# A change to a kernel

A Trainium2 kernel in Tile. Each change is traced through the code before it is run; then its result is given, and at the end why.

## The inputs

From the reference program:

~~~python
D_MODEL = 2048
BATCH = 1
SEQ = 256
DEPTH = 1
HEAD_DIM = 128
DIFF_HEADS = D_MODEL // 512
DIFF_V_DIM = 2 * HEAD_DIM
FOX_HEADS = D_MODEL // 256
Q_BLOCK = 128
ROPE_THETA = 10000.0
N_GROUPS = 4
EXPERTS_PER_GROUP = 8
N_EXPERTS = N_GROUPS * EXPERTS_PER_GROUP
TOP_K = 2
EXPERT_FF = D_MODEL // 4
MOE_BLOCK = 128
LN_EPS = 1e-5
DEEPNORM_ALPHA = (2 * DEPTH) ** 0.25
DEEPNORM_BETA = (8 * DEPTH) ** -0.25
DIFF_QK_COLS = DIFF_HEADS * 2 * HEAD_DIM
DIFF_V_COLS = DIFF_HEADS * DIFF_V_DIM
FOX_QK_COLS = FOX_HEADS * HEAD_DIM
FOX_V_COLS = FOX_HEADS * HEAD_DIM
GATE_COLS = 2 * D_MODEL
IN_SIZES = (DIFF_QK_COLS, DIFF_QK_COLS, DIFF_V_COLS, FOX_QK_COLS, FOX_QK_COLS, FOX_V_COLS, FOX_HEADS, GATE_COLS)
IN_COLS = sum(IN_SIZES)
IN_SPLITS = tuple(np.cumsum(IN_SIZES)[:-1].tolist())
VALUE_SEGMENTS = (2, 5)
kernel_name = "hybrid_diffattn_fox_hmoe_deepnorm"
~~~

The reference program's inputs, by name, type and shape:

~~~text
x: float32 [1, 256, 2048]
w_in: float32 [1, 2048, 10248]
b_forget: float32 [1, 8]
lam_q1: float32 [1, 128]
lam_k1: float32 [1, 128]
lam_q2: float32 [1, 128]
lam_k2: float32 [1, 128]
diff_norm_g: float32 [1, 4, 256]
w_proj_diff: float32 [1, 1024, 2048]
w_proj_fox: float32 [1, 1024, 2048]
w_out: float32 [1, 2048, 2048]
ln1_g: float32 [1, 2048]
ln1_b: float32 [1, 2048]
w_router_group: float32 [1, 2048, 4]
b_router_group: float32 [1, 4]
w_router_expert: float32 [1, 4, 2048, 8]
b_router_expert: float32 [1, 4, 8]
w_gate: float32 [1, 32, 2048, 512]
w_up: float32 [1, 32, 2048, 512]
w_down: float32 [1, 32, 512, 2048]
ln2_g: float32 [1, 2048]
ln2_b: float32 [1, 2048]
~~~

## The kernel

This version passes the check below. Parts that the changes do not touch are left out, as marked.

~~~python
import math
from collections import deque
from contextlib import ExitStack
import numpy as np
import concourse.bacc as bacc
import concourse.bass as bass
import concourse.tile as tile
from concourse import mybir
from concourse.bass_utils import run_bass_kernel_spmd
F32 = mybir.dt.float32
F32R = mybir.dt.float32r
BF = mybir.dt.bfloat16
I32 = mybir.dt.int32
AF = mybir.ActivationFunctionType
ALU = mybir.AluOpType
AX = mybir.AxisListType
PSUM = bass.MemoryType.PSUM
P = 128
S = 256
D = 2048
KD = D // P
HD = 128
IN_COLS = 10248
NE = 32
FF = 512
CAP = 64
MAXOV = 7
EPS = 1e-5
# ... lines 29 to 41 stand in the diff
    i = np.arange(P)
    c[:, C_ID:C_ID + P] = np.eye(P)
    c[:, C_TRI:C_TRI + P] = i[:, None] <= i[None, :]
    c[:, C_ONE:C_ONE + P] = 1.0
    c[:, C_IO1:C_IO1 + CAP] = 1 + np.arange(CAP)
# ... lines 47 to 52 stand in the diff
    ang = np.arange(S, dtype=np.float32)[:, None] * inv.astype(np.float32)[None, :]
    cos, sin = np.cos(ang).astype(np.float32), np.sin(ang).astype(np.float32)
    for t in range(2):
        q = slice(t * P, t * P + P)
        r[:, R_COS + t * P:R_COS + t * P + P] = np.concatenate([cos[q], cos[q]], 1)
        r[:, R_SIN + t * P:R_SIN + t * P + P] = np.concatenate([-sin[q], sin[q]], 1)
    return c, r
def bcast(ap, n):
    return bass.AP(tensor=ap.tensor, offset=ap.offset, ap=[[0, P], [1, n]])
class Fill:
    def __init__(self, width, apart):
        self.now, self.wait, self.live, self.width, self.apart, self.age = deque(), deque(), [], width, apart, 0
    def urgent(self, gen):
        self.now.append(gen)
    def add(self, gen):
        self.wait.append(gen)
# ... lines 69 to 75 left out
    def step_now(self):
        if self.now and not self._step(self.now[0]):
            self.now.popleft()
    def step_tasks(self):
        self.age += 1
        if self.wait and (not self.live or len(self.live) < self.width and self.age >= self.apart):
            self.live.append(self.wait.popleft())
            self.age = 0
        self.live = [g for g in self.live if self._step(g)]
# ... lines 85 to 95 left out
            self.step()
class Layer:
# ... lines 98 to 104 stand in the diff
        return self.small(*args, pool=self.tmpx, **kw)
    def rsqrt(self, v):
        self.nc.gpsimd.tensor_tensor(v, v, self.mhalf[:, :v.shape[-1]], op=ALU.pow)
        return v
    def stream(self, segs, lead, first):
# ... lines 110 to 119 stand in the diff
                else:
                    for j, m in ((0, 1), (1, 1), (2, 2)):
# ... lines 122 to 124 left out
        def split(t, src, n):
            nc.scalar.activation(t[:, 0, :, :n], src, AF.Copy)
            nc.vector.tensor_sub(t[:, 1, :, :n], src, t[:, 0, :, :n].bitcast(F32))
        def prep(h):
            i, j = divmod(h, 2)
# ... lines 130 to 136 stand in the diff
                        s["ahead"](k0 + 2 * j)
                    split(t, raws[i][:, 2 * j:2 * j + 2, :n], n)
                else:
                    for k in (0, 1) if j == 0 else (None,):
                        c = slice(0, 2) if k is None else slice(k, k + 1)
# ... lines 142 to 147 left out
        for i, (s, k0) in enumerate(plist):
            n, K = s["n"], s["K"]
            if k0 == 0:
                if s.get("before"):
                    s["before"]()
                s["ps"] = [self.pj.tile([P, 512], F32, name="pj", tag="pj", bufs=4) for _ in range(2)]
            if s.get("need"):
                s["need"](k0)
            for j in range(2):
                h = 2 * i + j
# ... lines 158 to 165 stand in the diff
                mm = nc.tensor.matmul
                ks = [(kk, k0 + 2 * j + kk, *s["lhs"](k0 + 2 * j + kk), slice(tt * P, tt * P + P), s["ps"][tt][:, :n]) for tt in range(2) for kk in range(2)]
# ... lines 168 to 184 left out
                if s.get("after"):
# ... lines 186 to 189 left out
            raws.pop(i)
    def load_x(self, k, m):
        (self.nc.sync if k > 3 else self.nc.scalar).dma_start(self.xn[k // 8][:, k % 8:k % 8 + m], self.a["xT"][:, k:k + m])
    def split_x(self, k, m=2):
        nc = self.nc
        c = slice(k % 8, k % 8 + m)
        x, h = self.xn[k // 8][:, c], self.xTh[k // 8][:, c]
        nc.scalar.activation(h, x, AF.Copy)
        nc.vector.tensor_sub(self.xTl[k // 8][:, c], x, h.bitcast(F32))
    def warm(self, n):
        o = self.at()
        for _ in range(n):
            self.nc.tensor.matmul(o[:, :2 * P], self.zero[:, :P], self.zero, start=True, stop=True)
    def x_lhs(self, k):
        return self.xTh[k // 8][:, k % 8], self.xTl[k // 8][:, k % 8]
    def at(self):
        return self.ps.tile([P, 512], F32, name="at", tag="at", bufs=3)
    def heads_task(self, rows, dst, h0, scale):
        nc = self.nc
        tr = None
        for t in range(3):
            if tr is not None:
                nc.scalar.activation(dst[:, h0:h0 + 4, (t - 1) * P:t * P], tr.rearrange("p (h d) -> p h d", h=4), AF.Copy, scale=scale)
            if t < 2:
                tr = self.at()
                for j in range(4):
                    nc.tensor.transpose(tr[:, j * P:(j + 1) * P], rows[t][:, j], self.ident)
                yield
    def rope_task(self, ps, dst, c, scale):
        nc = self.nc
        rot = []
        for t in range(2):
# ... lines 222 to 227 left out
            nc.vector.tensor_tensor(a, v, cos[:, None, :].to_broadcast([P, 4, HD]), op=ALU.mult)
# ... lines 229 to 234 left out
    def plain_task(self, ps, dst, c, scale):
        nc = self.nc
        rows = []
# ... lines 238 to 266 left out
    def diff_task(self, h, t):
# ... lines 268 to 292 left out
        of = self.att([P, S], "of", bufs=2)
        ss = self.att([P, 1], "ss", bufs=2)
        v = self.att([P, 1], "rv", bufs=2)
        nc.scalar.activation(of, o, AF.Square, accum_out=ss)
# ... lines 297 to 408 left out
    def mix_task(self, ps, n, which):
# ... lines 410 to 419 left out
        if which == 1:
            tr = None
            for t in range(3):
                yield
                if tr is not None:
                    k = 4 * n % 8
                    v = tr.rearrange("p (k q) -> p k q", k=4)
                    hi = self.mTh[n // 2][:, k:k + 4, (t - 1) * P:t * P]
                    nc.scalar.activation(hi, v, AF.Copy)
                    nc.vector.tensor_sub(self.mTl[n // 2][:, k:k + 4, (t - 1) * P:t * P], v, hi.bitcast(F32))
# ... lines 430 to 433 left out
    def router_prep(self):
# ... lines 435 to 437 left out
        for i in range(2):
            for j in (1, 0):
                m = self.small([P, 8, 36], "dg", bufs=1)
                nc.vector.tensor_tensor(m, w[:, 8 * i:8 * i + 8], b[:, j, 8 * i:8 * i + 8, None].to_broadcast([P, 8, 36]), op=ALU.mult)
                nc.vector.tensor_reduce(s[:, i, j], m.rearrange("p k e -> p e k"), axis=AX.X, op=ALU.add)
# ... lines 443 to 452 left out
    def load_xr(self, n):
        self.xr[n] = []
        for t in range(2):
            xr = self.small([P, 512], "sg", bufs=4)
            self.nc.sync.dma_start(xr, self.a["x"][0][t * P:(t + 1) * P, n * 512:(n + 1) * 512])
            self.xr[n].append(xr)
    def resid_task(self, ps, n):
# ... lines 460 to 462 left out
        for t in range(2):
            yield
            nc.vector.scalar_tensor_tensor(r[t], r[t], ALPHA, ps[t], op0=ALU.mult, op1=ALU.add)
# ... lines 466 to 476 left out
        for t in range(2):
            for k in range(4 * n, 4 * n + 4):
                nc.tensor.matmul(self.lg[:, t], rT[:, t, k % 4], self.gw[:, k], start=k + t == 0, stop=k + t == KD)
        for t in range(2 if n < 3 else 0):
            nc.scalar.activation(self.r_quarter(t, n), r[t].rearrange("p (c k) -> p k c", k=4), AF.Copy)
        if n < 2:
            self.load_xr(n + 2)
# ... lines 484 to 500 stand in the diff
        self.lam = self.small([P, 1], "lam", bufs=1)
        self.lamv = self.small([P, 4], "lamin", bufs=1)
        self.lnT = self.small([P, 2, KD], "lnT", bufs=1)
# ... lines 504 to 508 left out
        def lead(i):
            if i in (1, 2, 3):
                self.load_x(4 * i, 4)
            if i == 5:
                nc.sync.dma_start(self.rope, a["rope"])
                nc.sync.dma_start(self.cst, a["consts"])
            if i == 9:
                nc.sync.dma_start(self.dg, bcast(a["diff_norm_g"][0], 1024))
                nc.sync.dma_start(self.bf, bcast(a["b_forget"][0], 8))
# ... lines 518 to 523 left out
        def seg(w, n, K, lhs, done, **kw):
            segs.append(dict(w=w, n=n, K=K, lhs=lhs, done=done, **kw))
        def x_after(k):
            if k == KD - 2:
                nc.vector.tensor_copy(self.identb, self.ident)
                nc.vector.tensor_copy(self.maskb, self.rope[:, R_MASK:R_MASK + P])
        for c in range(2):
            seg(w5[c], 512, KD, self.x_lhs, lambda ps, c=c: fill.urgent(self.rope_task(ps, self.dq, c, SCALE)), ahead=self.split_x if c == 0 else None, after=x_after if c == 1 else None)
        for c in range(2):
            seg(w5[2 + c], 512, KD, self.x_lhs, lambda ps, c=c: fill.urgent(self.rope_task(ps, self.dk, c, 1.0)))
        for c in range(2):
# ... lines 535 to 543 stand in the diff
                for h in range(4):
                    for t in range(2):
# ... lines 546 to 550 left out
        for c in range(2):
            seg(w5[6 + c], 512, KD, self.x_lhs, lambda ps, c=c: fq_done(ps, c), before=start_fox if c == 0 else None)
        for c in range(2):
            seg(w5[8 + c], 512, KD, self.x_lhs, lambda ps, c=c: fill.urgent(self.plain_task(ps, self.fk, c, 1.0)))
        for c in range(3):
# ... lines 556 to 579 stand in the diff
            seg(w5[10 + n], 512, KD, self.x_lhs, lambda ps, n=n: fill.urgent(self.gate_task(ps, n, 0)))
            seg(wpd[n], 512, 8, lambda k: (self.ofh[:, k], self.ofl[:, k]),
                lambda ps, n=n: fill.urgent(self.mix_task(ps, n, 0)), before=start_u if n == 0 else None)
        for n in range(4):
            seg(w5[14 + n], 512, KD, self.x_lhs, lambda ps, n=n: fill.urgent(self.gate_task(ps, n, 1)), extra=ahead)
# ... lines 585 to 600 stand in the diff
                need=o_need if n == 0 else None, extra=o_extra)
        self.stream(segs, lead, first)
# ... lines 603 to 610 stand in the diff
    @staticmethod
    def late(e):
        if e < NE // 2 or e == NE - 1:
            return e - 3 if e % 2 and e > 1 else None
# ... lines 615 to 626 stand in the diff
                return
            src = next(self.src, None)
# ... lines 629 to 640 stand in the diff
        self.free.extend(self.used)
        self.used.clear()
# ... lines 643 to 652 stand in the diff
        self.norm = keep.tile([P, 2, 2], F32, name="norm")
        self.nbs = keep.tile([P, 2], F32, name="nbs")
# ... lines 655 to 662 left out
        L = self.small([P, 2, 36], "L", bufs=1)
        for t in range(2):
            nc.vector.scalar_tensor_tensor(L[:, t], self.gsum, nmu[:, t:t + 1], self.lg[:, t], op0=ALU.mult, op1=ALU.add)
        self.io1 = self.cst[:, C_IO1:C_IO1 + CAP]
        for t in range(2):
            nc.vector.scalar_tensor_tensor(L[:, t], L[:, t], rstd[:, t:t + 1], self.bsum, op0=ALU.mult, op1=ALU.add)
        self.q1 = keep.tile([P, 2, NE], F32, name="q1")
# ... lines 670 to 672 left out
    def norm_rows(self, t, n):
        nc = self.nc
        k = slice(4 * n, 4 * n + 4)
# ... lines 676 to 678 left out
        else:
            nc.scalar.activation(r, r, AF.Identity, scale=s, bias=b)
            nc.scalar.activation(self.rh[t][:, k], r, AF.Copy)
    def low_rows(self, t, n):
        k = slice(4 * n, 4 * n + 4)
        self.nc.vector.tensor_sub(self.rl[t][:, k], self.r_quarter(t, n), self.rh[t][:, k].bitcast(F32))
    def routing(self, L):
        nc, keep, small = self.nc, self.keep, self.small
# ... lines 687 to 691 left out
        nc.vector.tensor_reduce(gmax, L[:, :, 0:4], axis=AX.X, op=ALU.max)
        for t in range(2):
            nc.vector.scalar_tensor_tensor(r[:, t], L[:, t, 0:4], gmax[:, t:t + 1], self.cst[:, C_REV4:C_REV4 + 4], op0=ALU.is_equal, op1=ALU.mult)
        nc.vector.tensor_reduce(f, r, axis=AX.X, op=ALU.max)
        for t in range(2):
            nc.vector.tensor_scalar(pen[:, t], r[:, t], f[:, t:t + 1], -3.0e38, op0=ALU.is_lt, op1=ALU.mult)
        nc.vector.tensor_tensor(sel, L[:, :, 4:36].rearrange("p t (g e) -> p t g e", g=4), pen[:, :, :, None].to_broadcast([P, 2, 4, 8]), op=ALU.add)
        sel = sel.rearrange("p t g e -> p t (g e)")
        v = small([P, 2, 8], "v", bufs=1)
        key = small([P, 2, NE], "key", bufs=1)
        top = small([P, 2, 8], "top", bufs=1)
        M = small([P, 2, NE], "M", BF, bufs=1)
        E = [keep.tile([P, 2, NE], F32, name=f"E{i}") for i in range(2)]
        for t in range(2):
            nc.vector.max(v[:, t], sel[:, t])
        for t in range(2):
            nc.vector.scalar_tensor_tensor(key[:, t], sel[:, t], v[:, t, 1:2], self.cst[:, C_REV:C_REV + NE], op0=ALU.is_ge, op1=ALU.mult)
# ... lines 709 to 733 left out
    def choice_weights(self):
        nc, keep = self.nc, self.keep
# ... lines 736 to 741 left out
        nc.vector.tensor_reduce(gs, self.eg, axis=AX.X, op=ALU.add)
# ... lines 743 to 758 left out
    def gather(self, oh, xs, k, m=2, both=False):
# ... lines 760 to 774 left out
        at = self.flip = 1 - self.flip
# ... lines 776 to 806 left out
    def up(self, lhs, piece, release, hooks=()):
# ... lines 808 to 823 left out
    def room(self, name, shape):
# ... lines 825 to 838 left out
    def down(self, hs, piece, release, pT, cols, after=lambda i, t, c: None, first=False, inside=()):
        nc = self.nc
        def add(i, c, t, yh, yl):
# ... lines 842 to 844 left out
            a = self.acc[t][:, c]
# ... lines 846 to 849 left out
            self.after.append(lambda: after(i, t, c))
        for i, c in enumerate(cols):
# ... lines 852 to 855 left out
            else:
                w = [piece() for _ in hs]
            Y = self.ps.tile([P, 512], F32, name="Y", tag="Y", bufs=2)[:, :n]
            for k in range(4):
                for f in dict(inside).get((i, k), ()):
# ... lines 861 to 863 left out
                for j in range(2):
                    nc.tensor.matmul(Y[j * CAP:(j + 1) * CAP], hs[j % len(hs)][:, k], w[j % len(hs)][:, k * n:(k + 1) * n], start=k == 0, stop=k == 3)
# ... lines 866 to 870 left out
            for t in range(2):
                self.pend.append(lambda i=i, c=c, t=t, y=y: add(i, c, t, y[:, 0], y[:, 1]))
    def flush(self, n=1):
        for _ in range(n):
            if self.pend:
                self.pend.popleft()()
    def flush_after(self):
        while self.after:
            self.after.popleft()()
    def row(self, i):
        o = self.pt()
        self.nc.tensor.matmul(o, self.ident[:16, i:i + 1].to_broadcast([16, P]), self.rows, start=True, stop=True)
        return o
    def residual(self, n):
        nc = self.nc
        g, b = self.row(n), self.row(4 + n)
        for t in range(2):
            k = slice(4 * n, 4 * n + 4)
            v = self.work[:, t * 512:t * 512 + 512]
            a = self.acc[t][:, n * 512:(n + 1) * 512]
            nc.vector.tensor_tensor(v.rearrange("p (c k) -> p k c", k=4), self.rh[t][:, k].bitcast(F32), self.rl[t][:, k].bitcast(F32), op=ALU.add)
# ... lines 892 to 894 left out
    def moe(self):
        nc = self.nc
        self.slot, self.todo, self.after = {}, deque(), deque()
        pop = self.free.popleft
        groups = [(e, 4) for e in range(0, NE, 4)]
        nxt, rel = self.next_piece, self.release
        self.scratch = self.small([P, 1792], "scratch", bufs=1)
# ... lines 902 to 917 stand in the diff
            for n in (2, 3):
# ... lines 919 to 931 stand in the diff
                for k in range(0, KD - 4, 2):
                    hooks[k + (k == 0)].append(lambda k=k, oh=oh, xs=xs: self.gather(oh, xs, k + 4, both=k > 0))
                hooks[1].append(later)
# ... lines 935 to 937 left out
                hooks[12].append(lambda: self.todo.extend(weights()))
            else:
                hooks[2].append(lambda: self.flush(2))
                for k in (1, 3, 4):
                    hooks[k].append(lambda: self.todo and self.todo.popleft()())
                hooks[6].append(lambda e=e - 1, Gs=Gs: h.__setitem__(e % 3, self.act(Gs, f"h{e % 3}", self.slot[e][0])))
            if last:
                m = groups[g + 1]
                noh = self.places(*m)
                nxs = new_xs()
# ... lines 948 to 961 stand in the diff
            if last:
                for k in range(8, KD, 2):
                    self.gather(noh, nxs, k)
                self.todo.extend(self.spread(noh, *m))
                g, xs = g + 1, nxs
            f = self.late(e)
            if f is not None:
                inside = {(0, 2): [lambda Gs=Gs: h.__setitem__(f % 3, self.act(Gs, "wr1", self.slot[NE - 1][0]))]} if e == NE - 1 else {}
                hs = [h[f % 3], h[(f + 1) % 3]]
                self.down(hs, nxt, rel, self.slot[f][1], QUARTERS, first=f == 0, inside=inside)
            if e == 28:
                self.ln2_rows()
        self.tail([h[(NE - 2) % 3], h[(NE - 1) % 3]])
    def overflow_tables(self):
        nc, keep, small = self.nc, self.keep, self.small
        c = self.pt()
        for t in range(2):
            for i, E in enumerate((self.E0, self.E1)):
                nc.tensor.matmul(c[:NE, 0:1], E[:, t], self.ones[:, 0:1], start=t + i == 0, stop=t + i == 2)
        n = small([NE, 1], "ovn", bufs=1)
        nb = small([NE, 1], "ovb", bufs=1)
        nc.vector.tensor_copy(n, c[:NE, 0:1])
        nc.vector.tensor_scalar(nb, n, float(CAP), None, op0=ALU.is_gt)
        for i in (2, 3):
            nc.vector.scalar_tensor_tensor(nb, n, float(CAP * i), nb, op0=ALU.is_gt, op1=ALU.add)
        c = self.pt()[:, :2 * NE].rearrange("p (t e) -> p t e", t=2)
        nbb = nb[:, 0:1].to_broadcast([NE, P])
        nc.tensor.matmul(c[:, 0], nbb, self.cst[:NE, C_TRI:C_TRI + NE], start=True, stop=True)
        nc.tensor.matmul(c[:, 1], nbb, self.cst[:NE, C_ID:C_ID + NE], start=True, stop=True)
        room = self.room("Gs", [P, 512])
        end, q, m = (room[:, 64 * i:64 * i + 64].rearrange("p (t e) -> p t e", t=2) for i in range(3))
        base = room[:, 192:192 + NE]
        cmp = room[0:1, 256:512].rearrange("p (i e) -> p i e", i=8)
        nc.vector.tensor_copy(end, c)
        nc.vector.tensor_tensor(base, end[:, 0], end[:, 1], op=ALU.subtract)
        nc.vector.scalar_tensor_tensor(q, base[:, None, :].to_broadcast([P, 2, NE]), float(CAP), self.q1, op0=ALU.mult, op1=ALU.add)
        nc.vector.tensor_scalar(q, q, float(CAP), None, op0=ALU.subtract)
        nc.vector.scalar_tensor_tensor(q, self.q1, float(CAP), q, op0=ALU.is_gt, op1=ALU.mult)
        self.ov = keep.tile([P, 2, 2], F32, name="ov")
        for s, E in enumerate((self.E0, self.E1)):
            nc.vector.tensor_tensor(m, E, q, op=ALU.mult)
            nc.vector.tensor_reduce(self.ov[:, s], m, axis=AX.X, op=ALU.add)
# ... lines 1004 to 1033 stand in the diff
            p0 = self.room("sil", [P, 2, 2 * CAP]).rearrange("p s (t c) -> p s t c", t=2)
            nc.vector.memset(pv, 0.0)
            for t in range(2):
                for s in range(2):
                    nc.vector.tensor_scalar(p0[:, s, t], self.io1, self.ov[:, s, t:t + 1], None, op0=ALU.is_equal)
                    nc.vector.scalar_tensor_tensor(pv[:, t, 0], p0[:, s, t], self.w[:, s, t:t + 1], pv[:, t, 0], op0=ALU.mult, op1=ALU.add)
                nc.vector.tensor_tensor(oh[:, t, 0], p0[:, 0, t], p0[:, 1, t], op=ALU.add)
# ... lines 1041 to 1047 stand in the diff
            self.weigh(pv, wr)
            pT = self.turned(oh, 0, 2)
            Gs = self.up(lambda k: xs[:, k, :CAP], lambda: next(src), lambda: None)
            h = self.act(Gs, "h0", wr[:, :CAP])
            self.down([h], lambda: next(src), lambda: None, pT[:, 0], QUARTERS)
            self.flush(2)
            for t in range(2):
                for i, c in enumerate(LAST):
                    nc.vector.bn_stats(self.stats[:, t, i], self.acc[t][:, c])
# ... lines 1057 to 1070 stand in the diff
            self.flush()
            self.flush_after()
        self.ln2()
        self.overflow()
    def ln2(self):
# ... lines 1076 to 1086 left out
        turned = self.res[1].rearrange("p (k q) -> p k q", k=8)
        x = self.res[2].rearrange("p (t c) -> p t c", t=2)
        for n in range(2):
            c = slice(n * 512, n * 512 + 512)
            for t in range(2):
                nc.scalar.activation(x[:, t, c], self.acc[t][:, c], AF.Identity, scale=rstd[:, t:t + 1], bias=nbs[:, t:t + 1])
# ... lines 1093 to 1101 left out
        for n in range(2):
            for t in range(2):
                r = self.res[0][:, n * 1024 + t * 512:n * 1024 + (t + 1) * 512]
                nc.vector.scalar_tensor_tensor(r, self.acc[t][:, 1024 + n * 512:1536 + n * 512], nmu[:, t:t + 1], self.gb2[:, 0, n], op0=ALU.add, op1=ALU.mult)
                nc.vector.scalar_tensor_tensor(r, r, rstd[:, t:t + 1], self.gb2[:, 1, n], op0=ALU.mult, op1=ALU.add)
        for n in range(2):
            for t in range(2):
                nc.sync.dma_start(self.out["out"][t * P:(t + 1) * P, n * 512:(n + 1) * 512], self.res[0][:, n * 1024 + t * 512:n * 1024 + (t + 1) * 512])
            for k in (4 * n, 4 * n + 2):
                nc.sync.dma_start(self.out["outT"][:, k:k + 2], turned[:, k:k + 2])
def build(nc, tc, a, out, stop=None):
    L = Layer(nc, tc, a, out, stop)
    with ExitStack() as ctx:
        L.pool = lambda name, ctx=ctx, **kw: ctx.enter_context(tc.tile_pool(name=name, bufs=1, reuse_waits="tile", **kw))
        L.keep, L.big = L.pool("keep"), L.pool("big")
        ctx.enter_context(tc.manual_schedule())
        L.src, L.wq, L.free, L.used, L.pf, L.spare, L.turn, L.scratch, L.flip, L.pend = L.order(), deque(), deque(), deque(), 0, 0, 0, None, 0, deque()
        L.cst = L.keep.tile([P, C_ALL], F32, name="cst")
        L.mhalf = L.keep.tile([P, 2], F32, name="mhalf")
        nc.vector.memset(L.mhalf, -0.5)
        L.scratr = L.keep.tile([P, 1536], F32R, name="scratr")
        L.dram = L.pool("dram", ctx, space=bass.MemoryType.DRAM)
        L.lnK = L.keep.tile([P, 2, KD], F32, name="lnK")
        L.lnP = L.keep.tile([P, 2, KD], F32, name="lnP")
        with ExitStack() as first:
            L.tmp = L.pool("tmpa", first, side="right")
            L.pj, L.ps = L.pool("psp", first, space=PSUM), L.pool("psa", first, space=PSUM)
            with ExitStack() as att:
                L.tmpx = L.pool("tmpx", att)
                after = att.pop_all()
            def swap_pools():
                after.close()
                L.extra = L.pool("extra", ctx)
            L.swap_pools = swap_pools
            L.gsum = L.tmp.tile([P, 36], F32, name="gsum")
            L.bsum = L.tmp.tile([P, 36], F32, name="bsum")
            L.stats = L.tmp.tile([P, 2, 4, 6], F32, name="stats")
            L.trib = L.tmp.tile([P, 2 * P], BF, name="trib")
            L.lg = L.ps.tile([P, 2, 36], F32, name="lg")
            L.rope = L.tmpx.tile([P, R_ALL], F32, name="rope")
            L.zero = L.tmp.tile([P, 2 * P], BF, name="zero")
            L.identb = L.tmpx.tile([P, P], BF, name="identb")
            L.maskb = L.tmpx.tile([P, P], BF, name="maskb")
# ... lines 1145 to 1165 stand in the diff
    a["w_in3"] = packed(w_in[:, 5120:6152], 344)
# ... lines 1167 to 1174 stand in the diff
    a["ln1_kp"] = np.ascontiguousarray(gb.reshape(2, KD, P).transpose(2, 0, 1))
    a["ln2_kp"] = np.ascontiguousarray(np.stack([f("ln2_g")[0], f("ln2_b")[0]]).reshape(2, KD, P).transpose(2, 0, 1))
    a["ln1_pk"] = np.ascontiguousarray(gb.reshape(2, 4, P, 4).transpose(2, 0, 1, 3).reshape(P, 2, KD))
    return a
def kernel(**inputs):
    arrays = inputs_of(inputs)
    nc = bacc.Bacc("TRN2", target_bir_lowering=False, num_devices=1, dynamic_dma_scratch_size=1024)
    a = {n: nc.dram_tensor(n, v.shape, mybir.dt.from_np(v.dtype), kind="ExternalInput").ap() for n, v in arrays.items()}
    out = {n: nc.dram_tensor(n, v, F32, kind="ExternalOutput").ap() for n, v in (("out", (S, D // 2)), ("outT", (P, 8, S)))}
    with tile.TileContext(nc) as tc:
        build(nc, tc, a, out)
    res = run_bass_kernel_spmd(nc, [arrays], core_ids=[0])
    first = res.results[0]["outT"].transpose(2, 1, 0).reshape(S, D // 2)
    return np.concatenate([first, res.results[0]["out"]], 1).reshape(1, S, D)
~~~

## The check

Each version is built for the chip and then run in the instruction-level simulator with its race detector on. The run must end, and the outputs must be finite and agree with the reference within bounds. A version can fail by a data race, a semaphore race, a deadlock, NaN or inf, wrong values, a read of memory that it has not written, or a refusal by the build. The simulator fills memory that was never written with NaN and refuses most reads of bytes that still belong to an earlier tile. Tile gives a tile its slot at its first write; tiles of one tag take their slots in the order in which the code first writes them, while other ready work may be reordered; a deadlock over slots is found when the kernel is built. The race detector takes semaphore waits and drains, with what follows from them, as order. Queue order serves between TensorE's matmuls and transposes, except in the row-tile case below; on another engine it does not order a compute instruction's write after an earlier compute instruction's read, whatever the distance. It also counts as data races, when nothing orders them, two engines on one PSUM bank and 32-partition quadrant, reads included; two matmuls from different row tiles of one tiling mode into one bank and quadrant; and two Pool instructions in which different Q7 cores both read or both write the same 16 partitions, the cores being counted from each operand's start partition. A wait on an engine's compute instruction covers its earlier compute instructions. Most reads of SBUF or PSUM bytes last written under another tensor's name are refused, padding included.

## Change 1, to the kernel above

~~~diff
--- before.py
+++ after.py
@@ -29,13 +29,13 @@
 QUARTERS = [slice(0, 512), slice(512, 1024), slice(1024, 1536), slice(1536, 2048)]
 LAST = [slice(0, 256), slice(256, 768), slice(768, 1280), slice(1280, 1792), slice(1792, 2048)]
 SCRATCH = {"Gs": 0, "sil": 0, "w1e": 1024, "st": 256, "h0": 512, "h1": 768, "h2": 1024, "wr0": 1280, "wr1": 1536}
-EXTRA = ("ex0", "ex1", "ex2", "ex3", "ex4")
+EXTRA = ("ex0", "ex1", "ex2")
 ALPHA = 2.0 ** 0.25
 LAM_INIT = 0.8 - 0.6 * math.exp(-0.3 * 0)
 SCALE = HD ** -0.5
 NEG = -1.0e30
 C_ID, C_TRI, C_ONE, C_IO1 = 0, 128, 256, 384
-C_REV4, C_REV, C_IO8, C_ALL = 448, 452, 484, 492
+C_REV4, C_REV, C_IO8, C_INC, C_ALL = 448, 452, 484, 492, 524
 R_COS, R_SIN, R_MASK, R_ALL = 0, 256, 512, 640
 def shape_constants():
     c = np.zeros((P, C_ALL), np.float32)
@@ -47,6 +47,7 @@
     c[:, C_REV4:C_REV4 + 4] = 4 - np.arange(4)
     c[:, C_REV:C_REV + NE] = (NE - np.arange(NE)) / 64
     c[:, C_IO8:C_IO8 + 8] = np.arange(8)
+    c[:, C_INC:C_INC + NE] = np.where(np.arange(NE) % 2, 1023, 1)
     r = np.zeros((P, R_ALL), np.float32)
     r[:, R_MASK:R_MASK + P] = np.where(i[None, :] <= i[:, None], 0.0, NEG)
     inv = np.float32(10000.0) ** (-np.arange(0, HD, 2, dtype=np.float32) / np.float32(HD))
@@ -98,7 +99,10 @@
     def __init__(self, nc, tc, a, out, stop=None):
         self.nc, self.tc, self.a, self.out, self.stop = nc, tc, a, out, stop
     def big_tile(self, tag, shape, dtype, name=None):
-        return (self.last if tag in EXTRA[3:] else self.extra if tag in EXTRA else self.big).tile(shape, dtype, tag=tag, name=name or tag, bufs=1)
+        return (self.last if tag == EXTRA[1] else self.extra if tag in EXTRA else self.big).tile(shape, dtype, tag=tag, name=name or tag, bufs=1)
+    def two(self, tag, shape, dtype, name=None):
+        t = self.big_tile(tag, [P, 2, 2048], dtype, name)
+        return [t[:, i] if len(shape) == 1 else t[:, i].rearrange("p (a b) -> p a b", b=shape[1]) for i in range(2)]
     def small(self, shape, name, dtype=F32, bufs=None, pool=None):
         return (pool or self.tmp).tile(shape, dtype, name=name, tag=name, **({"bufs": bufs} if bufs else {}))
     def att(self, *args, **kw):
@@ -110,10 +114,13 @@
         nc = self.nc
         plist = [(s, k0) for s in segs for k0 in range(0, s["K"], 4)]
         raws, hls = {}, {}
+        ww, wh, hl = self.two("ww", [4, 512], F32), self.two("wh", [2048], F32), self.two("hl", [2048], F32R)
+        raw_room = [ww[1], wh[0].rearrange("p (k c) -> p k c", k=4), ww[0]]
+        hl_room = [v.rearrange("p (a b c) -> p a b c", a=2, b=2) for v in (*hl, wh[1].bitcast(F32R))]
         def load(i):
             if i < len(plist):
                 s, k0 = plist[i]
-                r = self.big_tile(f"w{i % 3}", [P, 4, 512], F32, name="raw")
+                r = raw_room[i % 3]
                 if i:
                     lead(i)
                     nc.sync.dma_start(r[:, :, :s["n"]], s["w"][k0 // 4])
@@ -130,7 +137,7 @@
             if i < len(plist):
                 s, k0 = plist[i]
                 n = s["n"]
-                t = self.big_tile(f"hl{h % 3}", [P, 2, 2, 512], F32R, name="hl")
+                t = hl_room[h % 3]
                 hls[h] = t
                 if i:
                     if s.get("ahead"):
@@ -158,8 +165,9 @@
                 prep(h + 2)
                 if j == 0:
                     load(i + 3)
-                    if i + 3 >= len(plist):
-                        self.free.append(f"w{i % 3}")
+                    if i + 2 == len(plist):
+                        assert i % 3 == 0
+                        self.free.append("ww")
                     if s.get("extra"):
                         s["extra"]()
                 t = hls.pop(h)
@@ -484,17 +492,15 @@
     def phase_a(self):
         nc, a = self.nc, self.a
         w5, w3 = a["w_in5"], a["w_in3"]
-        B = self.big_tile
+        B = self.two
         self.fill = fill = Fill(2, 5)
         self.sg, self.xr, self.ck = {}, {}, {}
         self.ident = self.cst[:, C_ID:C_ID + P]
         self.ones = self.cst[:, C_ONE:C_ONE + P]
-        self.xn = [B(g, [P, 8, S], F32, name="xn") for g in ("fq", "fk")]
-        self.xTh = [B(f"xTh{i}", [P, 8, S], F32R) for i in range(2)]
-        self.xTl = [B(f"xTl{i}", [P, 8, S], F32R) for i in range(2)]
-        self.dq = B("dq", [P, 8, S], F32)
-        self.dk = B("dk", [P, 8, S], F32)
-        self.dv = B("dv", [P, 2, 1024], F32)
+        self.xn = B("fqk", [8, S], F32, name="xn")
+        self.xTh, self.xTl = B("xTh", [8, S], F32R), B("xTl", [8, S], F32R)
+        self.dq, self.dk = B("dqk", [8, S], F32)
+        self.dv, self.fv = B("dfv", [2, 1024], F32)
         self.dg = self.small([P, 1024], "dg", bufs=1)
         self.bf = self.small([P, 8], "bf", bufs=1)
         self.br = self.small([P, 36], "br", bufs=1)
@@ -535,9 +541,8 @@
             seg(w5[4 + c], 512, KD, self.x_lhs, lambda ps, c=c: fill.urgent(self.v_task(ps, self.dv, c)))
         def start_fox():
             fill.add(self.lam_task())
-            self.fq, self.fk = B("fq", [P, 8, S], F32), B("fk", [P, 8, S], F32)
-            self.fv = B("fv", [P, 2, 1024], F32)
-            self.ofh, self.ofl = B("of0", [P, 8, S], F32R, name="ofh"), B("of1", [P, 8, S], F32R, name="ofl")
+            self.fq, self.fk = B("fqk", [8, S], F32)
+            self.ofh, self.ofl = B("of", [8, S], F32R)
         def fq_done(ps, c):
             fill.urgent(self.plain_task(ps, self.fq, c, SCALE))
             if c == 0:
@@ -556,24 +561,23 @@
             seg(w3[c], 344, KD, self.x_lhs, lambda ps, c=c: fv_done(ps, c))
         def start_u():
             fill.drain_tasks()
-            self.m = [B("dq", [P, D], F32, name="m0"), B("dk", [P, D], F32, name="m1")]
-            self.foh, self.fol = B("fo0", [P, 8, S], F32R, name="foh"), B("fo1", [P, 8, S], F32R, name="fol")
+            self.m = B("dqk", [D], F32, name="m")
+            self.foh, self.fol = B("fo", [8, S], F32R)
             for g in range(4):
                 for t in range(2):
                     fill.add(self.fox_task(g, t))
         def start_f():
             fill.drain_tasks()
-            self.mTh = [B("fq", [P, 8, S], F32R, name="mTh"), B("fk", [P, 8, S], F32R, name="mTh")]
-            self.mTl = [B("dv", [P, 8, S], F32R, name="mTl"), B("fv", [P, 8, S], F32R, name="mTl")]
+            self.mTh, self.mTl = B("fqk", [8, S], F32R, name="mTh"), B("dfv", [8, S], F32R, name="mTl")
             self.gw = self.small([P, KD, 36], "gw", bufs=1)
             nc.sync.dma_start(self.gw, a["w_r"])
             fill.add(self.router_prep())
             nc.gpsimd.tensor_copy(self.trib, self.cst[:, C_TRI:C_TRI + S])
             self.swap_pools()
-            self.free.extend(EXTRA[:3])
+            self.free.append(EXTRA[0])
         def ahead():
             self.pf += 1
-            if self.pf % 2 == 0:
+            if self.pf % 4 == 0:
                 self.load_expert(1)
         wpd, wpf, wo = a["w_proj_diff"], a["w_proj_fox"], a["w_out"]
         for n in range(4):
@@ -585,16 +589,22 @@
             seg(wpf[n], 512, 8, lambda k: (self.foh[:, k], self.fol[:, k]),
                 lambda ps, n=n: fill.urgent(self.mix_task(ps, n, 1)), before=start_f if n == 0 else None, extra=ahead)
         def start_o():
-            self.r = [B(g, [P, 2, KD // 2, P], F32, name="r") for g in ("of0", "of1")]
-            self.free.extend(("xTl0", "xTl1", "xTh0", "xTh1"))
+            self.r = [v.rearrange("p (t k) q -> p t k q", t=2) for v in B("of", [KD, P], F32, name="r")]
+            self.free.extend(("xTl", "xTh"))
+            self.work = self.big_tile(EXTRA[2], [P, D], F32, name="work")
+            self.rows = self.work[:16, 1024:1536]
+            nc.sync.dma_start(self.rows, a["ln_rows"])
+            nc.gpsimd.tensor_scalar(self.rows[:8], self.rows[:8], ALPHA, None, op0=ALU.mult)
         def o_need(k0):
             if k0 == 12:
                 fill.drain()
-                self.free.extend(("dq", "dk", "fo0", "fo1"))
+                self.free.extend(("dqk", "fo"))
                 self.load_xr(0)
                 self.load_xr(1)
         def o_extra():
-            self.load_expert(1)
+            self.pf += 1
+            if self.pf % 2 == 0:
+                self.load_expert(1)
         for n in range(4):
             seg(wo[n], 512, KD, lambda k: (self.mTh[k // 8][:, k % 8], self.mTl[k // 8][:, k % 8]),
                 lambda ps, n=n: fill.urgent(self.resid_task(ps, n)), before=start_o if n == 0 else None,
@@ -603,8 +613,8 @@
         fill.drain()
     def order(self):
         for e in range(NE):
-            for j in range(8):
-                yield self.a["w_up" if j % 2 else "w_gate"][0, e].rearrange("(j p k) c -> j p k c", p=P, k=4)[j // 2]
+            for j in range(4):
+                yield self.a["w_gu"][e, j]
             if self.late(e) is not None:
                 yield from self.order_down(self.late(e))
         yield from self.order_down(NE - 2)
@@ -615,12 +625,13 @@
         return e - 2 if e % 2 == 0 and e < NE - 2 else None
     def order_down(self, e):
         if e == NE - 2:
-            for i in range(8):
-                yield self.a["w_down_end"][i].rearrange("p (k c) -> p k c", c=512)
+            yield self.a["w_down_ends"][0]
+            for i in range(3):
+                yield self.a["w_down_end"][i]
+            yield self.a["w_down_ends"][1]
         else:
             for c in range(4):
-                for i in (e, e + 1):
-                    yield self.a["w_down"][i, c]
+                yield self.a["w_dn"][e // 2, c]
     def load_expert(self, n):
         for _ in range(n):
             if len(self.free) <= self.spare:
@@ -629,12 +640,16 @@
             if src is None:
                 return
             tag = self.free.popleft()
-            t = self.big_tile(tag, [P, 2048], F32, name="we")
-            self.nc.sync.dma_start(t[:, :4 * src.shape[2]].rearrange("p (k c) -> p k c", k=4), src)
-            self.wq.append((t, tag))
+            t = self.big_tile(tag, [P, 4096], F32, name="we")
+            n = src.shape[1]
+            self.nc.sync.dma_start(t[:, :n], src)
+            if n == 4096:
+                self.wq.append((t[:, :2048], None))
+            self.wq.append((t[:, n - 2048:n], tag))
     def next_piece(self):
         t, tag = self.wq.popleft()
-        self.used.append(tag)
+        if tag:
+            self.used.append(tag)
         return t
     def release(self):
         n = len(self.used)
@@ -643,10 +658,9 @@
         self.load_expert(n)
     def ln1(self):
         nc, keep = self.nc, self.keep
-        self.free.append("hl2")
+        self.free.append("wh")
         self.load_expert(len(self.free))
-        self.rh = [self.big_tile(g, [P, KD, P], F32R, name="rh") for g in ("fq", "fk")]
-        self.rl = [self.big_tile(g, [P, KD, P], F32R, name="rl") for g in ("dv", "fv")]
+        self.rh, self.rl = self.two("fqk", [KD, P], F32R, name="rh"), self.two("dfv", [KD, P], F32R, name="rl")
         mv = self.small([P, 2, 2], "mv", bufs=1)
         for t in range(2):
             nc.vector.bn_aggr(mv[:, t], self.stats[:, t])
@@ -902,16 +916,14 @@
         self.yt = self.small([P, 2, 512], "yt", F32R, bufs=1)
         oh = self.oh
         def new_xs():
-            x = [self.big_tile(f"hl{i}", [P, KD // 2, 4 * CAP], F32, name="xs") for i in range(2)]
+            x = self.two("hl", [KD // 2, 4 * CAP], F32, name="xs")
             return lambda k: x[k // 8][:, k % 8]
         xs = new_xs()
         self.gather(oh, xs, 0, m=1)
         self.gather(oh, xs, 1, m=1)
         for t in range(2):
             self.low_rows(t, 1)
-        self.free.append("of0")
         self.gather(oh, xs, 2)
-        self.load_expert(1)
         for t in range(2):
             self.norm_rows(t, 2)
         def later():
@@ -919,13 +931,13 @@
                 for t in range(2):
                     nc.scalar.activation(self.rh[t][:, 4 * n:4 * n + 4], self.r_quarter(t, n), AF.Copy)
                     self.low_rows(t, n)
-            self.free.append("of1")
+            self.free.append("of")
             self.load_expert(1)
         g, h, Gs = 0, [None] * 3, None
         for e in range(NE):
             e0, n = groups[g]
             j = e % 2
-            self.spare = {2: 2, 5: 1, 28: 1, 31: 3}.get(e, 0)
+            self.spare = {2: 1, 28: 1, 31: 1}.get(e, 0)
             hooks = {k: [] for k in range(KD)}
             last = e == e0 + n - 1 and e < NE - 1
             if e == 0:
@@ -948,14 +960,9 @@
                 for k in range(0, 8, 2):
                     hooks[8 + k].append(lambda k=k, noh=noh, nxs=nxs: self.gather(noh, nxs, k))
             if e == 3:
-                self.acc = [self.big_tile(pop(), [P, D], F32, name="acc") for _ in range(2)]
+                self.acc = self.two(pop(), [D], F32, name="acc")
             if e == 4:
                 hooks[8].append(self.overflow_tables)
-            if e == 6:
-                self.work = self.big_tile(pop(), [P, D], F32, name="work")
-                self.rows = self.work[:16, 1024:1536]
-                nc.sync.dma_start(self.rows, self.a["ln_rows"])
-                nc.gpsimd.tensor_scalar(self.rows[:8], self.rows[:8], ALPHA, None, op0=ALU.mult)
             if e in (9, 10, 13, 14):
                 hooks[8].append(lambda n=(e - 9) // 4 * 2 + (e - 9) % 4: self.residual(n))
             Gs = self.up(lambda k: xs(k)[:, (e - e0) * CAP:(e - e0 + 1) * CAP], nxt, rel, hooks)
@@ -1004,30 +1011,31 @@
         nc.vector.tensor_tensor(cmp, end[0:1, 0, None, :].to_broadcast([1, 8, NE]), self.cst[0:1, C_IO8:C_IO8 + 8, None].to_broadcast([1, 8, NE]), op=ALU.is_le)
         ef = small([1, 8], "ovf", bufs=1)
         nc.vector.tensor_reduce(ef, cmp, axis=AX.X, op=ALU.add)
-        self.ovi = keep.tile([1, 16], I32, name="ovi")
+        self.ovi = keep.tile([1, 24], I32, name="ovi")
         nc.vector.tensor_scalar(self.ovi[:, 0:8], ef, float(NE - 1), None, op0=ALU.min)
         nc.vector.tensor_copy(self.ovi[:, 8:9], end[0:1, 0, NE - 1:NE])
+        nc.vector.tensor_tensor(cmp, cmp, self.cst[0:1, None, C_INC:C_INC + NE].to_broadcast([1, 8, NE]), op=ALU.mult)
+        nc.vector.tensor_reduce(ef, cmp, axis=AX.X, op=ALU.add)
+        nc.vector.tensor_scalar(self.ovi[:, 16:24], ef, 15361.0, None, op0=ALU.min)
     def overflow(self):
         nc, tc = self.nc, self.tc
-        tags = [self.free.popleft() for _ in range(6)]
+        tags = [self.free.popleft() for _ in range(3)]
         n = nc.values_load(self.ovi[0:1, 8:9], min_val=0, max_val=MAXOV)
         with tc.For_i(0, n, 1) as b:
             e = nc.values_load(self.ovi[0:1, bass.ds(b, 1)], min_val=0, max_val=NE - 1, engines=[mybir.EngineType.SP])
+            d = nc.values_load(self.ovi[0:1, bass.ds(b + 16, 1)], min_val=0, max_val=15361, engines=[mybir.EngineType.SP])
             def pieces():
-                i = 0
+                up, down = self.a["w_gu"].rearrange("e j p c -> (e j p) c"), self.a["w_dn"].rearrange("e j p (i c) -> (e j p i) c", i=2)
                 for j in range(4):
-                    for name in ("w_gate", "w_up"):
-                        w = self.a[name][0].rearrange("e d c -> (e d) c")[bass.ds(e * D, D), :].rearrange("(j p k) c -> j p k c", j=4, p=P)[j]
-                        t = self.big_tile(tags[i % 4], [P, 2048], F32, name="we")
-                        i += 1
-                        nc.sync.dma_start(t.rearrange("p (k c) -> p k c", k=4), w)
-                        yield t
+                    t = self.two(tags[j % 2], [2048], F32, name="we")
+                    for i in range(2):
+                        nc.sync.dma_start(t[i], up[bass.ds(e * 512 + j * P, P), i * 2048:i * 2048 + 2048])
+                        yield t[i]
                 for j in range(4):
-                    w = self.a["w_down"].rearrange("e j p k c -> (e j p) k c")[bass.ds(e * 512 + j * P, P)]
-                    t = self.big_tile(tags[i % 4], [P, 2048], F32, name="we")
-                    i += 1
-                    nc.sync.dma_start(t.rearrange("p (k c) -> p k c", k=4), w)
-                    yield t
+                    if j % 2 == 0:
+                        t = self.two(tags[j // 2], [2048], F32, name="we")
+                    nc.sync.dma_start(t[j % 2], down[bass.ds(d + j * 256, P, 2)])
+                    yield t[j % 2]
             src = pieces()
             oh = self.scratr[:, :512].rearrange("p (t a s) -> p t a s", t=2, a=4)[:, :, :2]
             pv = self.small([P, 2, 2, CAP], "pw", bufs=1)
@@ -1041,7 +1049,7 @@
                 nc.vector.tensor_scalar(oh[:, t, 1], p0[:, 0, t], 0.0, None, op0=ALU.mult)
             nc.vector.tensor_scalar(self.ov, self.ov, float(CAP), None, op0=ALU.subtract)
             oh = self.scratr[:, :512].rearrange("p (t s) -> p t s", t=2)[:, :, :P]
-            xs = self.big_tile(tags[5], [P, KD, P], F32, name="xs")
+            xs = self.big_tile(tags[2], [P, KD, P], F32, name="xs")
             for k in range(0, KD, 2):
                 self.gather(oh, lambda k: xs[:, k], k)
             wr = self.room("wr0", [P, 2 * CAP])
@@ -1057,14 +1065,15 @@
             self.ln2()
     def ln2_rows(self):
         nc = self.nc
-        self.gb2 = self.big_tile(self.free.popleft(), [P, 2, 2, 512], F32, name="gb2")
+        t = self.two(self.free.popleft(), [D], F32, name="gb2")
+        self.gb2, self.res = t[0].rearrange("p (i n c) -> p i n c", i=2, n=2), [t[1]]
         for i in range(2):
             for n in range(2):
                 nc.scalar.activation(self.gb2[:, i, n], self.row(10 + 4 * i + n), AF.Copy)
     def tail(self, hs):
         nc = self.nc
         self.stats = self.room("st", [P, 2, len(LAST) * 6]).rearrange("p t (c s) -> p t c s", s=6)
-        self.res = [self.big_tile(self.free.popleft(), [P, D], F32, name="res") for _ in range(3)]
+        self.res += self.two(self.free.popleft(), [D], F32, name="res")
         self.spare = 0
         self.down(hs, self.next_piece, self.release, self.slot[NE - 1][1], LAST, lambda i, t, c: nc.vector.bn_stats(self.stats[:, t, i], self.acc[t][:, c]))
         for _ in range(2):
@@ -1145,21 +1154,22 @@
             L.phase_a()
             L.ln1()
         L.last = L.pool("last", ctx)
-        L.free.extend(EXTRA[3:])
-        L.load_expert(2)
+        L.free.append(EXTRA[1])
+        L.load_expert(1)
         L.tmp, L.ps = L.pool("tmpm", side="right"), L.pool("psm", space=PSUM)
         L.moe()
 def packed(w, n):
     return np.ascontiguousarray(w.reshape(-1, 4, P, w.shape[1] // n, n).transpose(3, 0, 2, 1, 4))
 def inputs_of(inputs):
     f = lambda n: np.ascontiguousarray(np.asarray(inputs[n]))
-    a = {n: f(n) for n in ("x", "b_forget", "diff_norm_g", "w_proj_diff", "w_proj_fox", "w_out", "w_gate", "w_up", "w_down")}
+    a = {n: f(n) for n in ("x", "b_forget", "diff_norm_g", "w_proj_diff", "w_proj_fox", "w_out")}
     a["consts"], a["rope"] = shape_constants()
     we = f("w_router_expert")[0].transpose(1, 0, 2).reshape(D, 32)
     wr = np.concatenate([f("w_router_group")[0], we], 1)
     a["w_r"] = np.ascontiguousarray(wr.reshape(KD, P, 36).transpose(1, 0, 2))
     a["b_r"] = np.concatenate([f("b_router_group")[0], f("b_router_expert")[0].reshape(32)])
-    a["w_down"] = np.ascontiguousarray(a["w_down"][0].reshape(NE, 4, P, 4, 512).transpose(0, 3, 2, 1, 4))
+    a["w_gu"] = np.stack([f(n)[0].reshape(NE, 4, P, 2048) for n in ("w_gate", "w_up")], 3).reshape(NE, 4, P, 4096)
+    a["w_dn"] = np.ascontiguousarray(f("w_down")[0].reshape(NE // 2, 2, 4, P, 4, 512).transpose(0, 4, 3, 1, 2, 5)).reshape(NE // 2, 4, P, 4096)
     a["xT"] = np.ascontiguousarray(a["x"][0].T.reshape(KD, P, S).transpose(1, 0, 2))
     w_in = f("w_in")[0]
     a["w_in5"] = packed(np.concatenate([w_in[:, :5120], w_in[:, 6152:]], 1), 512)
@@ -1167,8 +1177,8 @@
     for n in ("w_proj_diff", "w_proj_fox", "w_out"):
         a[n] = packed(a[n][0], 512)
     end = f("w_down")[0, NE - 2:].reshape(2, 4, P, D).transpose(2, 0, 1, 3)
-    cols = lambda i, c: np.ascontiguousarray(end[:, i, :, c]).reshape(P, -1)
-    a["w_down_end"] = np.stack([cols(slice(0, 2), c) if c.stop - c.start == 256 else cols(slice(i, i + 1), c) for c in LAST for i in range(1 if c.stop - c.start == 256 else 2)], 0)
+    cols = lambda c: np.ascontiguousarray(end[..., c]).reshape(P, -1)
+    a["w_down_ends"], a["w_down_end"] = (np.stack([cols(c) for c in LAST if c.stop - c.start == n], 0) for n in (256, 512))
     a["lam_v"] = np.ascontiguousarray(np.stack([f(n)[0] for n in ("lam_q1", "lam_k1", "lam_q2", "lam_k2")], 1))
     a["ln_rows"] = np.concatenate([f(n)[0].reshape(4, 512) for n in ("ln1_g", "ln1_b", "ln2_g", "ln2_b")], 0)
     gb = np.stack([f("ln1_g")[0], f("ln1_b")[0]])
~~~

### Trace

1. Hunks in order.
- `EXTRA` shrinks to three tags; `cst` grows to 524 columns with `C_INC`.
- `big_tile` sends ex1 to `last`; `two` makes one [P,2,2048] tile and returns halves.
- `stream`: per-load tiles w0..w2 and hl0..hl2 become views of three tiles "ww", "wh", "hl"; only "ww" is freed.
- `phase_a`: pairs merge into fqk, xTh, xTl, dqk, dfv, of, fo; `fv` now shares a tile with `dv`.
- `start_f`, `ahead`, `start_o`, `o_need`, `o_extra`: fewer tags are freed and prefetch rates halve; `work` and `rows` move to `start_o` on ex2.
- `order`, `order_down`, `load_expert`, `next_piece`: 4096-column pieces queued as two halves.
- `ln1` frees "wh"; `moe`: xs, acc, spare, free of "of".
- Overflow: `ovi` has 24 columns, new register `d`, three tags.
- `ln2_rows`, `tail`: gb2 and res[0] share a tile.
- `build` and host: new layouts w_gu, w_dn, w_down_ends.

2. The stream rooms. `raw_room = [ww[1], wh[0]..., ww[0]]` holds float32 weights by DMA. `hl_room` is hl[0], hl[1] (tile dtype F32R) and `wh[1].bitcast(F32R)`. Loads 0,1,2 go to ww[1], wh[0], ww[0]; prep h=0,1,2 goes to hl[0], hl[1], wh[1]. No two rooms overlap in bytes: each half is 2048×4 = 8 KiB. `split` writes `t[:, 0, :, :n]` and `t[:, 1, :, :n]` before the matmuls of that h read them, since `prep(h + 2)` is traced two half-steps ahead.

3. Is a rewrite of a room ordered after its reads now that tile release no longer does it? `load(i + 3)` is traced at j == 0 of step i, after `prep(h + 2)`; raw i was read by prep(2i) and prep(2i+1), traced at h = 2i−2 and 2i−1. So the DMA follows those reads in trace order, and Tile tracks write-after-read by access history. For hl: prep(h+2) writes room (h+2)%3 = (h−1)%3, read by the matmuls of step h−1, already traced. Closed by the modulus 3.

4. Is the third room a legal operand? "wh" is now a float32 tensor whose first half a SP DMA writes as float32 and whose second half ScalarE and VectorE write through an F32R view and TensorE reads as F32R. The writers of the bytes that the matmul reads carry the F32R view, so those bytes are rounded. The earlier code kept DMA-written and F32R tiles under separate tensors (`hl` against `raw`). Whether a check goes per tensor rather than per byte range, the Trainium skill does not say; the printed lines show no violation, and the risk stays open.

5. The assert. plist: w5 first ten segments split as 2+2+2+2+2 = 10 of K=16, 4 entries each, 40; w3 3×4 = 12; w5[10..17] 8×4 = 32; wpd 4×2 and wpf 4×2 = 16; wo 16. Total 116. `i + 2 == 116` gives i = 114, 114 % 3 = 0, which holds. Raw 114 sits in ww[1], read by prep(228), prep(229), traced at h = 226, 227; raw 113 in ww[0] earlier. Raw 115 is in wh[0], not in "ww". Freeing "ww" at h = 228 is safe. "wh" is freed in `ln1`, after the stream; h = 230 uses room 230 % 3 = 2, done by then. "hl" goes to `new_xs` in `moe`.

6. Tag succession. fqk: xn, fq/fk, mTh, rh, as before per half. dfv: dv and fv together, then mTl, rl; of: ofh/ofl, r, freed in `later` once both halves are read. The dropped early free of "of0" removes a reuse only. `r` halves: [KD,P] split t=2 gives [P,2,8,128], the old shape. `m = B("dqk", [D])` takes the one-dimension branch.

7. Space. Old `big`: 22 tags of 8 KiB (w×3, hl×3, xT×4, dq, dk, dv, fq, fk, fv, of×2, fo×2 = 20; the count is 20, 160 KiB). New: ww, wh, hl, fqk, xTh, xTl, dqk, dfv, of, fo = 10×16 = 160 KiB. `extra`: 24 KiB before, ex0 16 + ex2 8 = 24 now. `last`: 16 both. Growth: 128 bytes of `cst` and 32 of `ovi`. The total cannot be formed from the printed pools.

8. Piece supply. Tags in rotation: ex0, xTl, xTh, dqk, fo, ww, wh, ex1, of = 9 of two pieces. acc takes one at e = 3: spare 1 at e = 2 keeps one in `free`. A tag is appended to `used` only with its second half, so `release` after the first half frees nothing and n = 0. After the second half the tag is reloaded, both halves having been traced provided `up` releases after its matmuls; those lines are left out. At e = 28 spare 1 holds a tag for `ln2_rows`; at e = 31 one for `tail`, which gives res = 1 + 2 = 3. From e = 31 on, 4 + 4 + 5 loads are consumed; the overflow needs 3 tags, out of 9 − 3 = 6 returned once the source is empty. `n = src.shape[1]` shadows the loop count, but `range(n)` is already evaluated.

9. Layouts. w_gu[e, j] is gate then up per partition, rows (j p k), the old order. w_dn[pair, c]: transpose gives (pair, colq, p, i, k, c), halves e then e+1; `late` returns even values (e−3 for odd e, e−2 for even e), so e//2 is right. `end[..., c]` is (P, i, k, c): 2048 wide for 256 columns, 4096 for 512, split by expert. Order ends[0], three middles, ends[1] matches `LAST`; a 2048 load queues one piece `t[:, 0:2048]`.

10. Overflow index. Row of `down` is pair·1024 + j·256 + 2p + i. `cmp` is 1 for the first e experts; increments 1, 1023, 1, …: e = 1 gives 1, e = 2 gives 1024, e = 31 gives 15·1024 + 1 = 15361; e = 32 gives 16384, clamped to 15361. Highest row 15361 + 768 + 254 = 16383 of 16384. A builder bound of start + P·step would give 15361 + 768 + 256 = 16385, one over; how a strided `bass.ds` is bounded is not printed. `d` reads columns 16..22, written. `ef` is rewritten after its read on VectorE, ordered by Tile.

11. Loop tiles. t[0] and t[1] of one tag are yielded in turn; tags[0] is retaken at j = 2 after pieces 0,1 were consumed. xs on tags[2] is disjoint.

12. The moved `rows` block. ex2 lies in `extra`, opened in `start_f`, before `start_o`. The Pool op reads and writes partitions 0..7, core 0 only. Neighbours on Pool are the `trib` copy, the adds of `mix_task` and `rsqrt`, on 128 partitions from start 0, each core on its own 16. Its DMA write precedes it. `work` columns 0..1023 are written in `residual` before use.

13. Weighing. No printed line leads to a certain fault: assert, indices, tag counts and layouts close. Open risks, by first meeting: a build refusal over the F32R view of "wh", the strided dynamic slice, or space. The riskiest new access is the reload of "ww" while the stream ends, closed by `if i + 2 == len(plist)` with i % 3 == 0. The forecast is a pass.

Verdict before the run: it passes the check (chance of passing: 62 in 100).

### Result

The version deadlocked.

~~~text
DeadlockException: Deadlock detected!
Tile pw_5255 (needed by I-5256, InstTensorTensor from kernel.py::794) is waiting for a slot of tag 'pw' (without tag= or offset=, a tile's tag is its name) of pool 'tmpm' (bufs=1); all of that tag's slots are held by pw_5170.
Tile xs_5030 (needed by I-5070, InstActivation from kernel.py::786) is waiting for a slot of tag 'hl' of pool 'big' (bufs=1); all of that tag's slots are held by xs_4751.
Tile o_5108 (needed by I-5109, InstMatmult from kernel.py::780) is waiting for a slot of tag 'o' (without tag= or offset=, a tile's tag is its name) of pool 'psm' (bufs=3); all of that tag's slots are held by o_5061, o_5076, o_5093.
Tile we_5123 (needed by I-5124, InstDMACopy from kernel.py::645) is waiting for a slot of tag 'wh' of pool 'big' (bufs=1); all of that tag's slots are held by we_4968.
If the tiles on a line above must be live at the same time, raise bufs= for their tag or give some of them another tag.
  line 1194, in kernel: with tile.TileContext(nc) as tc:
~~~

## Trying a fix

The message lists four slot waits. `o_5108`, wanted by TensorE, waits for `o` slots held by `o_5061`, `o_5076`, `o_5093`; those likely await ScalarE's evacuation, whose I-5070 needs `xs_5030`, waiting for `hl`, held by `xs_4751`. The hooks at `8 + k` gather into `nxs` while the current `up` still has to read `xs(8)` to `xs(15)`. Its last matmuls stand behind I-5109 in TensorE's queue, so `xs_4751` is never released. The `wh` and `pw` lines likely follow from this stall. `new_xs` set it off: `self.two("hl", ...)` joins halves that die at different times. A repair can release half 0 alone. Two 8 KiB tags do so without another 16 KiB tile; `stream` must allocate the same tags. The other printed merged tags change hands after both halves' reads are traced.

~~~diff
--- before.py
+++ after.py
@@ -115,5 +115,6 @@
         plist = [(s, k0) for s in segs for k0 in range(0, s["K"], 4)]
         raws, hls = {}, {}
-        ww, wh, hl = self.two("ww", [4, 512], F32), self.two("wh", [2048], F32), self.two("hl", [2048], F32R)
+        ww, wh = self.two("ww", [4, 512], F32), self.two("wh", [2048], F32)
+        hl = [self.big_tile(f"hl{i}", [P, 2048], F32R, name="hl") for i in range(2)]
         raw_room = [ww[1], wh[0].rearrange("p (k c) -> p k c", k=4), ww[0]]
         hl_room = [v.rearrange("p (a b c) -> p a b c", a=2, b=2) for v in (*hl, wh[1].bitcast(F32R))]
@@ -917,5 +918,5 @@
         oh = self.oh
         def new_xs():
-            x = self.two("hl", [KD // 2, 4 * CAP], F32, name="xs")
+            x = [self.big_tile(f"hl{i}", [P, KD // 2, 4 * CAP], F32, name="xs") for i in range(2)]
             return lambda k: x[k // 8][:, k % 8]
         xs = new_xs()
~~~

At hook 8 the old half 0 has had its last read traced at k = 7, so `hl0` can pass to `nxs` while `hl1` still feeds matmuls 8 to 15; the upper gathers come after `up`. The `big` total stays 160 KiB, since two 8 KiB tags replace one of 16 KiB, and `hl` never enters `free`. A later slot cycle in the tail or overflow, or the F32R view of `wh`, may still show; a pass is likelier. Chance of passing: 76 in 100.

The patched version was refused by the build.

~~~text
DOES NOT COMPILE: [INTERNAL_ERROR] [NCC_INLA001] Unhandled exception with message: === BIR verification failed ===
Reason: Instruction output is consumed by FP32r matmult I-193 but is not rounded to FP32r
Instruction: I-137
Opcode: DMACopy
Instruction Source: (DMACopy: I-137)Source Kernel "kernel:"File "kernel.py",line 127
Output index: 0
Argument AP:
Access Pattern: [[4096,128],[1,2048]]
Offset: 0
Memory Location: {wh_127}@SB<0,109312>(128x16384)#Internal DebugInfo: <wh_127||[128, 2, 2048]>
[cut]
~~~

### A second try, on top of the first

The deadlock is gone, and a refusal that it hid shows. Step 4 left this risk open. I-137, a DMACopy, writes `[[4096,128],[1,2048]]` at offset 0 of `wh_127`, which is `wh[0]`, the raw room of load 1. The FP32r matmul I-193 reads `wh_127` too, and by the printed rooms only through `wh[1]`, so the rounding rule goes by tensor. The line `hl_room` with `wh[1].bitcast(F32R)` set it off. Each tensor must hold one kind, "wh" must stay 16 KiB for `load_expert`, and `xs` keeps its two separate 8 KiB tags. So `wh` takes two split rooms, tag `hl0` the third raw and `hl1` the third split room; raw and xs halves share tags over time only. The other printed F32R pairs hold one dtype each.

~~~diff
--- before.py
+++ after.py
@@ -115,8 +115,7 @@
         plist = [(s, k0) for s in segs for k0 in range(0, s["K"], 4)]
         raws, hls = {}, {}
-        ww, wh = self.two("ww", [4, 512], F32), self.two("wh", [2048], F32)
-        hl = [self.big_tile(f"hl{i}", [P, 2048], F32R, name="hl") for i in range(2)]
-        raw_room = [ww[1], wh[0].rearrange("p (k c) -> p k c", k=4), ww[0]]
-        hl_room = [v.rearrange("p (a b c) -> p a b c", a=2, b=2) for v in (*hl, wh[1].bitcast(F32R))]
+        ww, wh = self.two("ww", [4, 512], F32), self.two("wh", [2048], F32R)
+        raw_room = [ww[1], self.big_tile("hl0", [P, 4, 512], F32, name="raw"), ww[0]]
+        hl_room = [v.rearrange("p (a b c) -> p a b c", a=2, b=2) for v in (*wh, self.big_tile("hl1", [P, 2048], F32R, name="hl"))]
         def load(i):
             if i < len(plist):
~~~

Every writer of `wh` and of the `hl1` room is now `split` through F32R, and DMA writes only `ww` and the `hl0` room, so the refusal's ground is gone. The total stays 160 KiB. Raw 115 now lies in `hl0`, still not in "ww", and the assert still holds with 116 entries; h = 231 now uses `wh[0]`, and `ln1` frees "wh" after the stream. The handover of `xs` stays split. A further fault hidden by the build remains possible. Chance of passing: 80 in 100.

The patched version passed the check.

The runs confirm both faults: after the first patch the deadlock did not return, and after the second the refusal was gone as well; the patched version passed the check and was not run on a chip. The patch cures both. It gives up one tile for "hl"; the other merged tiles and larger pieces stay. That I-5109 stands ahead of the old `xs` tile's last reads was a guess at the left-out bodies of `gather` and `up`. The message lists four waits and does not join them into one cycle; how they join, and that the old half 0 is last read before hook 8, rest on those bodies too. That `split` is the only writer of the split rooms rests in part on left-out lines of `prep`. The second patch changes which tensor holds a room, as the build demands; by the printed lines the bytes read through `wh[1]` were already written through the F32R view before it.

## Why change 1 failed

A tile is released only after all its accessors, so a one-slot tag can pass on only when every part of its tile is dead. The Trainium skill, "PSUM — Partial Sum Buffer", states that matmuls start and complete in program order. Before the change, tags `f"hl{i}"` let chunks 0..7 pass on alone.

The refusal has its own rule: where an FP32r matmul reads a tensor, this build counts a float32 DMA write from a kernel input into that tensor as unrounded input, even, by the printed rooms, in bytes that the matmul does not read. Separate `raw` and `hl` tiles had kept the two kinds apart.

On a chip. The build stops while the instructions are being ordered, so no program exists and nothing reaches a chip.

The trace in hindsight. No step ran the `moe` loop over "hl". Step 5 ends with ""hl" goes to `new_xs` in `moe`", and step 6 follows fqk, dfv, of and dqk but skips this tag. At e = 3 a second xs tile is first written while the first still has reads to come. Step 13's claim that the tag counts close is false for "hl", its claim that no printed line leads to a certain fault is false as well, and the access that it ranks riskiest, the reload of "ww", is not the one that failed.

Step 4 asked the right question about "wh", and the second run answered it: the check goes by tensor. Its argument from the bytes that the matmul reads was therefore no protection, and its words that the printed lines show no violation are false: the float32 load into `wh[0]` is one. The pass leaves no refusal over the strided slice or over space. The counts 116, 20 tags and 15361 recount correctly.

To carry over. When two single-slot tags are merged into one tile, check every place where the tag is taken again: if any part of the new tile is first written while any part of the old tile still has accesses to come, the new tile waits for them, and the build deadlocks where they stand behind work that waits for the new tile. Check also that the halves may share a tensor: a rule on how a matmul's input was written can hold for the whole tensor.
